# A change to a kernel

A Trainium2 kernel in Tile. Each change is traced through the code before it is run; then its result is given, and at the end why.

## The inputs

From the reference program:

~~~python
D_MODEL = 1024
BATCH = 1
SEQ = 512
DEPTH = 2
N_META = 16
CHUNK = 64
SUB = 16
RET_HEADS = 4
RET_DK = 128
RET_DV = 128
GLA_HEADS = 4
GLA_DK = 64
GLA_DV = 128
GLA_GATE_RANK = 16
GLA_TAU = 16.0
D_FF = 2816
CONV_W = 3
ROPE_BASE = 10000.0
EPS = 1e-6
RET_QK = RET_HEADS * RET_DK
RET_V = RET_HEADS * RET_DV
GLA_QK = GLA_HEADS * GLA_DK
GLA_V = GLA_HEADS * GLA_DV
D_MIX = RET_V + GLA_V
IN_SPLITS = (RET_QK, RET_QK, RET_V, RET_V, GLA_QK, GLA_QK, GLA_V, GLA_V, GLA_GATE_RANK)
IN_WIDTH = 2 * RET_QK + 2 * RET_V + 2 * GLA_QK + 2 * GLA_V + GLA_GATE_RANK
kernel_name = "hybrid_retention_gla_convffn"
_drawn_inputs = setup_inputs
def setup_inputs(seed: int = 0) -> dict:
    key = jax.random.key(seed)
    ks = jax.random.split(key, 18)
    nrm = lambda k, shape, s: jax.random.normal(k, shape, jnp.float32) * s
    gain = lambda k, shape: 1.0 + 0.02 * jax.random.normal(k, shape, jnp.float32)
    return {
        "x": nrm(ks[0], (BATCH, SEQ, D_MODEL), 1.0),
        "meta_tokens": nrm(ks[1], (N_META, D_MODEL), 1.0),
        "pre_mix_norm": gain(ks[2], (DEPTH, D_MODEL)),
        "w_in": nrm(ks[3], (DEPTH, D_MODEL, IN_WIDTH), D_MODEL ** -0.5),
        "gla_gate_w2": nrm(ks[4], (DEPTH, GLA_GATE_RANK, GLA_QK), GLA_GATE_RANK ** -0.5),
        "gla_gate_b": nrm(ks[5], (DEPTH, GLA_QK), 0.1),
        "ret_norm_w": gain(ks[6], (DEPTH, RET_V)),
        "gla_norm_w": gain(ks[7], (DEPTH, GLA_V)),
        "w_out": nrm(ks[8], (DEPTH, D_MIX, D_MODEL), D_MIX ** -0.5),
        "post_mix_norm": gain(ks[9], (DEPTH, D_MODEL)),
        "pre_ffn_norm": gain(ks[10], (DEPTH, D_MODEL)),
        "ffn_up": nrm(ks[11], (DEPTH, D_MODEL, 2 * D_FF), D_MODEL ** -0.5),
        "ffn_conv_w": nrm(ks[12], (DEPTH, CONV_W, 2 * D_FF), CONV_W ** -0.5),
        "ffn_conv_b": nrm(ks[13], (DEPTH, 2 * D_FF), 0.02),
        "ffn_down": nrm(ks[14], (DEPTH, D_FF, D_MODEL), D_FF ** -0.5),
        "post_ffn_norm": gain(ks[15], (DEPTH, D_MODEL)),
    }
def setup_inputs(seed=0):
    import zlib
    import numpy as np
    out = dict(_drawn_inputs(seed))
    spreads = {}
    factors = {'ret_norm_w': 2.885, 'gla_norm_w': 3.08, 'post_ffn_norm': 2.822}
    for name, (base, spread) in spreads.items():
        noise = np.random.default_rng([zlib.crc32(name.encode()), seed]).standard_normal(out[name].shape)
        drawn = base * np.exp(spread * noise) if base else spread * noise
        out[name] = __import__('jax').numpy.asarray(drawn.astype(out[name].dtype))
    for name, factor in factors.items():
        out[name] = (out[name] * factor).astype(out[name].dtype)
    return out
~~~

## The kernel

This version passes the check below.

~~~python
import math
from contextlib import ExitStack
import concourse.bass as bass
import concourse.tile as tile
from concourse import mybir
from concourse._compat import with_exitstack
F16 = mybir.dt.float16
F32 = mybir.dt.float32
U8 = mybir.dt.uint8
AF = mybir.ActivationFunctionType
ALU = mybir.AluOpType
P = 128
NMETA = 16
SEQ = 512
L = NMETA + SEQ
D = 1024
KD = D // P
DEPTH = 2
INW = 3600
DFF = 2816
KF = DFF // P
NH = 4
EPS = 1e-6
TAU = 16.0
ROPE_BASE = 10000.0
CHUNKS = [(0, 128), (128, 128), (256, 128), (384, 128), (512, 16)]
SPLIT = 256
LEVELS = [64, 32, 16, 8, 4, 2, 1]
WX = [400, 272, 144, 16]
SX = 8.0
SW = 128.0
SA = 8.0
IXW = 1.0 / (SX * SW)
IW = 1.0 / SW
IAW = 1.0 / (SA * SW)
C_RQ, C_RK, C_RV, C_RG, C_GQ, C_GK, C_GV, C_GR, C_GA = 0, 512, 1024, 1536, 2048, 2304, 2560, 3072, 3584
R_PRE, R_POST, R_PREF, R_POSTF, R_RET, R_GLA, R_GB = 0, 16, 32, 48, 64, 72, 80
NROW = 84
class Block:
    def __init__(self, kern, src, nk, cols, width, tag):
        self.kern, self.src, self.nk, self.cols, self.width = kern, src, nk, cols, width
        self.tag = tag
        self.done = False
    def fetch(self):
        if self.done:
            return
        self.done = True
        nc = self.kern.nc
        n = sum(w for _, w in self.cols)
        st = self.kern.stage.tile([P, self.nk * n], F32, tag="stage", name="st")
        stv = st.rearrange("p (k c) -> p k c", k=self.nk)
        off = 0
        for c0, w in self.cols:
            nc.sync.dma_start(stv[:, :, off : off + w], self.src[:, c0 : c0 + w].rearrange("(k p) c -> p k c", p=P))
            off += w
        self.units = []
        for o in range(0, n, self.width):
            w = min(self.width, n - o)
            u = self.kern.wpool.tile([P, 2, self.nk, w], F16, tag="unit", name="unit")
            s = stv[:, :, o : o + w]
            nc.scalar.activation(u[:, 0], s, AF.Copy, scale=SW)
            nc.vector.scalar_tensor_tensor(out=u[:, 1], in0=s, scalar=SW, in1=u[:, 0], op0=ALU.mult, op1=ALU.subtract)
            self.units.append(u)
class Kern:
    def __init__(self, ctx, tc, a):
        self.tc, self.nc, self.a = tc, tc.nc, a
        nc = self.nc
        pool = lambda name, bufs, **kw: ctx.enter_context(tc.tile_pool(name=name, bufs=bufs, **kw))
        self.const = pool("const", 1)
        self.stage = pool("stage", 2)
        self.wpool = pool("wpool", 12)
        self.gen = pool("gen", 42)
        self.small = pool("small", 4)
        self.pmm = pool("pmm", 3, space=bass.MemoryType.PSUM)
        self.pmx = pool("pmx", 5, space=bass.MemoryType.PSUM)
        self.bg = []
    def spawn(self, gen):
        self.bg.append(gen)
    def tick(self, n=1):
        for _ in range(n):
            while self.bg:
                gen = self.bg.pop(0)
                try:
                    next(gen)
                except StopIteration:
                    continue
                self.bg.append(gen)
                break
    def drain(self):
        while self.bg:
            self.tick()
    def g(self, shape, dt=F32, name="g"):
        return self.gen.tile(shape, dt, tag="g", name=name)
    def sm(self, shape, name, dt=F32, bufs=None):
        return self.small.tile(shape, dt, tag=name, name=name, **({"bufs": bufs} if bufs else {}))
    def mm(self, shape, name="mm"):
        return self.pmm.tile(shape, F32, tag="mm", name=name)
    def mx(self, shape, name="mx"):
        return self.pmx.tile(shape, F32, tag="mx", name=name)
    def constants(self):
        nc, a, c = self.nc, self.a, self.const
        self.ident = c.tile([P, P], F32, name="ident")
        nc.sync.dma_start(self.ident, a["c_ident"])
        rows = [self.g([P, P], F32, "rows") for i in range(5)]
        r0 = rows[0]
        for nm, off in (("pre_mix_norm", R_PRE), ("post_mix_norm", R_POST), ("pre_ffn_norm", R_PREF), ("post_ffn_norm", R_POSTF),
                        ("ret_norm_w", R_RET), ("gla_norm_w", R_GLA), ("gla_gate_b", R_GB)):
            n = 2 * a[nm].shape[1] // P
            nc.scalar.dma_start(r0[off : off + n, :], a[nm].rearrange("l (t p) -> (l t) p", p=P))
        nc.scalar.dma_start(rows[1][:88, :], a["ffn_conv_b"].rearrange("l (t p) -> (l t) p", p=P))
        cw = a["ffn_conv_w"].rearrange("l i (t p) -> (l i t) p", p=P)
        for i in range(3):
            nc.scalar.dma_start(rows[2 + i][:88, :], cw[88 * i : 88 * (i + 1), :])
        pt = self.mx([P, 512], "ptc")
        nc.tensor.transpose(pt[:, :NROW], r0[:NROW, :], self.ident[:NROW, :NROW])
        for i in range(4):
            nc.tensor.transpose(pt[:, 96 + 88 * i : 96 + 88 * (i + 1)], rows[1 + i][:88, :], self.ident[:88, :88])
        self.par = c.tile([P, NROW], F32, name="par")
        nc.vector.tensor_copy(self.par, pt[:, :NROW])
        self.cvec = c.tile([P, 4 * 88], F32, name="cvec")
        nc.vector.tensor_copy(self.cvec, pt[:, 96 : 96 + 352])
        self.pars = c.tile([P, 48], F32, name="pars")
        nc.vector.tensor_scalar(out=self.pars, in0=self.par[:, 0:48], scalar1=SX, scalar2=None, op0=ALU.mult)
        self.ones = c.tile([P, P], F32, name="ones")
        nc.gpsimd.memset(self.ones, 1.0)
        self.mhalf = c.tile([P, 8], F32, name="mhalf")
        nc.gpsimd.memset(self.mhalf, -0.5)
    def mixer_constants(self):
        nc, a, c = self.nc, self.a, self.const
        self.cosT = c.tile([P, L], F32, name="cosT")
        self.sinT = c.tile([P, L], F32, name="sinT")
        self.dtab = c.tile([P, NH, L], F32, name="dtab")
        self.mask = c.tile([P, len(LEVELS), 64], U8, name="mask")
        mf = self.g([P, len(LEVELS), 64], F32, "maskf")
        nc.sync.dma_start(mf, a["c_mask"].rearrange("p (l c) -> p l c", l=len(LEVELS)))
        nc.gpsimd.tensor_copy(out=self.mask, in_=mf)
        nc.sync.dma_start(self.cosT, a["c_cos"])
        nc.sync.dma_start(self.sinT, a["c_sin"])
        nc.sync.dma_start(self.dtab, a["c_decay"].rearrange("p (h t) -> p h t", h=NH))
    def rstd(self, ss, n, scale, eps, w=P):
        nc = self.nc
        t = self.sm([P, 8], "rs_t")
        r = self.sm([P, 8], "rs_r")
        nc.vector.tensor_scalar(out=t[:w, :n], in0=ss, scalar1=scale, scalar2=eps, op0=ALU.mult, op1=ALU.add)
        nc.gpsimd.tensor_tensor(out=r[:w, :n], in0=t[:w, :n], in1=self.mhalf[:w, :n], op=ALU.pow)
        return r
    def split(self, dst, src, n0, n1):
        self.nc.scalar.activation(dst[:, 0, n0:n1], src, AF.Copy)
        self.nc.vector.tensor_tensor(out=dst[:, 1, n0:n1], in0=src, in1=dst[:, 0, n0:n1], op=ALU.subtract)
    def token_rstd(self, acc, n0, n1):
        nc = self.nc
        n = n1 - n0
        nk = next(i for i in range(1, 9) if n % i == 0 and n // i <= P)
        w = n // nk
        st = self.mx([P, 8], "nst")
        for i in range(nk):
            nc.tensor.matmul(st[:w, i : i + 1], acc[:, i * w : (i + 1) * w], self.ones[:, :1], start=True, stop=True)
        r = self.rstd(st[:w, :nk], nk, 1.0 / D, EPS, w)
        bc = self.mx([P, 272], "nbc")
        for i in range(nk):
            dg = self.sm([P, P], "ndg")
            nc.vector.tensor_scalar(out=dg[:w, :w], in0=self.ident[:w, :w], scalar1=r[:w, i : i + 1], scalar2=None, op0=ALU.mult)
            nc.tensor.matmul(bc[:, i * w : (i + 1) * w], self.ones[:w, :], dg[:w, :w], start=True, stop=True)
        return bc
    def sumsq(self, acc, k, src, n, last):
        nc = self.nc
        if k == 0:
            nc.scalar.activation(acc[:, :n], src, AF.Square)
        else:
            sq = self.sm([P, 272], "sq", bufs=3)
            nc.scalar.activation(sq[:, :n], src, AF.Square)
            eng = nc.vector if last else nc.gpsimd
            eng.tensor_tensor(out=acc[:, :n], in0=acc[:, :n], in1=sq[:, :n], op=ALU.add)
    def post_norm(self, m, acc, n0, n1, rpost):
        nc = self.nc
        n = n1 - n0
        bc = self.token_rstd(acc, n0, n1)
        acc2 = self.sm([P, 272], "acc", bufs=4)
        for k in range(KD):
            t = self.sm([P, 272], "tmp")
            nc.vector.scalar_tensor_tensor(out=t[:, :n], in0=m[k][:, n0:n1], scalar=self.par[:, rpost + k : rpost + k + 1],
                                           in1=bc[:, :n], op0=ALU.mult, op1=ALU.mult)
            nc.gpsimd.tensor_tensor(out=self.h[:, k, n0:n1], in0=self.h[:, k, n0:n1], in1=t[:, :n], op=ALU.add)
            self.sumsq(acc2, k, self.h[:, k, n0:n1], n, True)
        return acc2
    def pre_norm(self, acc2, xh, n0, n1, rpre):
        nc = self.nc
        n = n1 - n0
        bc = self.token_rstd(acc2, n0, n1)
        for k in range(KD):
            t = self.sm([P, 272], "tmp")
            nc.vector.scalar_tensor_tensor(out=t[:, :n], in0=self.h[:, k, n0:n1], scalar=self.pars[:, rpre + k : rpre + k + 1],
                                           in1=bc[:, :n], op0=ALU.mult, op1=ALU.mult)
            self.split(xh[k], t[:, :n], n0, n1)
    def product(self, ps, units, rhs, n0, n1, m=P, first=True, last=True):
        nc = self.nc
        n = n1 - n0
        tot = len(units)
        for i, (u, k, x) in enumerate(zip(units, range(tot), rhs)):
            w, kk = u
            st, sp = first and i == 0, last and i == tot - 1
            nc.tensor.matmul(ps[:m, :n], w[:, 0, kk, :m], x[:, 0, n0:n1], start=st, stop=False)
            nc.tensor.matmul(ps[:m, :n], w[:, 0, kk, :m], x[:, 1, n0:n1], start=False, stop=False)
            nc.tensor.matmul(ps[:m, :n], w[:, 1, kk, :m], x[:, 0, n0:n1], start=False, stop=sp)
    def load_x(self):
        nc, a = self.nc, self.a
        self.xh = [self.g([P, 2, L], F16, "xh") for _ in range(KD)]
        self.h = self.const.tile([P, KD, L], F32, name="h")
        ss = self.const.tile([P, 8], F32, name="ss")
        nc.vector.memset(ss, 1.0)
        xs, ys = [], []
        for t, (c0, w) in enumerate(CHUNKS):
            xt = self.wpool.tile([P, D], F32, tag="unit", name="xt")
            if t == 0:
                nc.sync.dma_start(xt[:NMETA, :], a["meta_tokens"])
                nc.sync.dma_start(xt[NMETA:, :], a["x"][0, : P - NMETA, :])
            else:
                nc.sync.dma_start(xt[:w, :], a["x"][0, c0 - NMETA : c0 - NMETA + w, :])
            xs.append(xt)
        for t, (c0, w) in enumerate(CHUNKS):
            y = self.wpool.tile([P, D], F32, tag="unit", name="yt")
            nc.scalar.activation(y[:w], xs[t][:w], AF.Square, accum_out=ss[:w, t : t + 1])
            r = self.rstd(ss[:, t : t + 1], 1, 1.0 / D, EPS)
            nc.vector.tensor_scalar(out=y[:w], in0=xs[t][:w], scalar1=r[:w, 0:1], scalar2=None, op0=ALU.mult)
            ys.append(y)
        groups = [(0, 2, 0, 256), (2, 5, 256, 528)]
        for t0, t1, n0, n1 in groups:
            for k in range(KD):
                pt = self.mx([P, 272], "ptx")
                for t in range(t0, t1):
                    c0, w = CHUNKS[t]
                    nc.tensor.transpose(pt[:, c0 - n0 : c0 - n0 + w], ys[t][:w, k * P : (k + 1) * P], self.ident[:w, :w])
                n = n1 - n0
                nc.scalar.activation(self.xh[k][:, 0, n0:n1], pt[:, :n], AF.Copy, scale=self.pars[:, R_PRE + k : R_PRE + k + 1])
                nc.vector.scalar_tensor_tensor(out=self.xh[k][:, 1, n0:n1], in0=pt[:, :n], scalar=self.pars[:, R_PRE + k : R_PRE + k + 1],
                                               in1=self.xh[k][:, 0, n0:n1], op0=ALU.mult, op1=ALU.subtract)
        self.xs = xs
    def raw_h(self):
        nc = self.nc
        for t0, t1, n0, n1 in [(0, 2, 0, 256), (2, 5, 256, 528)]:
            for k in range(KD):
                if k % 4 == 0:
                    yield
                pt = self.mx([P, 272], "pth")
                for t in range(t0, t1):
                    c0, w = CHUNKS[t]
                    nc.tensor.transpose(pt[:, c0 - n0 : c0 - n0 + w], self.xs[t][:w, k * P : (k + 1) * P], self.ident[:w, :w])
                nc.scalar.activation(self.h[:, k, n0:n1], pt[:, : n1 - n0], AF.Copy)
    def plan(self):
        a = self.a
        self.blocks, self.key = [], {}
        def add(key, *args):
            self.key[key] = len(self.blocks)
            self.blocks.append(Block(self, *args))
        for l in range(DEPTH):
            w = a["w_in"][l]
            add((l, "ga"), w, KD, [(C_GA, 16)], 128, "u")
            for nm, c0, n in (("gk", C_GK, 1), ("gq", C_GQ, 1), ("gv", C_GV, 2)):
                for i in range(n):
                    add((l, nm, i), w, KD, [(c0 + 256 * i, 256)], 128, "u")
            two = lambda nm, c0, i: add((l, nm, i), w, KD, [(c0 + 256 * i, 256)], 128, "u")
            for nm, c0 in (("rk", C_RK), ("rq", C_RQ), ("rv", C_RV)):
                two(nm, c0, 0)
            two("gr", C_GR, 0)
            two("gr", C_GR, 1)
            two("rg", C_RG, 0)
            for nm, c0 in (("rk", C_RK), ("rq", C_RQ), ("rv", C_RV), ("rg", C_RG)):
                two(nm, c0, 1)
            for i in range(4):
                add((l, "out", i), a["w_out"][l], KD, [(256 * i, 256)], 128, "u")
            for i in range(KF // 2):
                add((l, "upa", i), a["ffn_up"][l], KD, [(256 * i, 256)], 128, "u")
                add((l, "upg", i), a["ffn_up"][l], KD, [(DFF + 256 * i, 256)], 128, "u")
            if l < DEPTH - 1:
                for i in range(4):
                    for kk, nk in ((0, 8), (8, 8), (16, 6)):
                        add((l, "dn", i, kk), a["ffn_down"][l][kk * P : (kk + nk) * P], nk, [(256 * i, 256)], 128, "u")
            else:
                for i in range(2):
                    for kk in range(0, KF, 2):
                        add((l, "dn", i, kk), a["ffn_down"][l][kk * P : (kk + 2) * P], 2, [(512 * i, 512)], 512, "u")
        self.ahead = 4
    def block(self, *key):
        i = self.key[key]
        for j in range(i, min(len(self.blocks), i + self.ahead)):
            self.blocks[j].fetch()
        return self.blocks[i].units
    def project(self, u, evac, half, m=P):
        n0, n1 = ((0, SPLIT), (SPLIT, L))[half]
        ps = self.mm([P, 272], "pj")
        self.product(ps, [(u, k) for k in range(KD)], self.xh, n0, n1, m=m)
        evac(ps[:m, : n1 - n0], n0, n1)
    def vt_evac(self, vt):
        return lambda ps, n0, n1: self.nc.scalar.activation(vt[:, n0:n1], ps, AF.Copy, scale=IXW)
    def v_natural(self, vt):
        nc = self.nc
        vn = self.g([P, 4, P], F32, "vn")
        vnt = self.sm([16, P], "vnt", bufs=6)
        pt = self.mx([P, 4, P], "ptv")
        pt2 = self.mx([P, P], "ptv2")
        for j in range(4):
            nc.tensor.transpose(pt[:, j, :], vt[:, j * P : (j + 1) * P], self.ident)
        nc.tensor.transpose(pt2[:16, :], vt[:, 512:528], self.ident)
        nc.scalar.activation(vn, pt, AF.Copy)
        nc.scalar.activation(vnt, pt2[:16, :], AF.Copy)
        return lambda j: vn[:, j, :] if j < 4 else vnt
    def head_out(self, blocks, vn, wcol, gate, merged, ret):
        nc = self.nc
        o = self.mx([P, 4, P], "o")
        o2 = self.mx([P, P], "o2")
        for i in range(5):
            wi = CHUNKS[i][1]
            dst = o[:, i, :] if i < 4 else o2[:wi, :]
            for j in range(i + 1):
                wj = CHUNKS[j][1]
                nc.tensor.matmul(dst, blocks(j, i)[:wj], vn(j), start=j == 0, stop=j == i)
        yield
        mv = self.sm([P, 5, 2], "mv")
        nc.gpsimd.memset(mv[:, 4, :], 1.0)
        for i in range(5):
            wi = CHUNKS[i][1]
            src = o[:, i, :] if i < 4 else o2[:wi, :]
            st = self.sm([P, 6], "bst", bufs=8)
            nc.vector.bn_stats(out=st[:wi], in_=src)
            nc.vector.bn_aggr(out=mv[:wi, i, :], in_=st[:wi])
        if ret:
            r = self.rstd(mv[:, :, 1], 5, 1.0, EPS)
        else:
            q = self.sm([P, 5], "ms")
            nc.vector.tensor_tensor(out=q, in0=mv[:, :, 0], in1=mv[:, :, 0], op=ALU.mult)
            nc.vector.tensor_tensor(out=q, in0=q, in1=mv[:, :, 1], op=ALU.add)
            r = self.rstd(q, 5, 1.0, EPS * 64.0)
        yield
        on = self.g([P, 4, P], F32, "on")
        ont = self.sm([16, P], "ont", bufs=2)
        onv = lambda i: on[:, i, :] if i < 4 else ont
        for i in range(5):
            wi = CHUNKS[i][1]
            src = o[:, i, :] if i < 4 else o2[:wi, :]
            if ret:
                nc.vector.tensor_scalar(out=onv(i), in0=src, scalar1=mv[:wi, i, 0:1], scalar2=r[:wi, i : i + 1],
                                        op0=ALU.subtract, op1=ALU.mult)
            else:
                nc.vector.tensor_scalar(out=onv(i), in0=src, scalar1=r[:wi, i : i + 1], scalar2=None, op0=ALU.mult)
        while gate[0] is None:
            yield
        for t0, t1, n0, n1 in [(0, 2, 0, SPLIT), (2, 5, SPLIT, L)]:
            yield
            pt = self.mx([P, 272], "pto")
            for t in range(t0, t1):
                c0, w = CHUNKS[t]
                nc.tensor.transpose(pt[:, c0 - n0 : c0 - n0 + w], onv(t), self.ident[:w, :w])
            t = self.sm([P, 272], "tmp")
            n = n1 - n0
            nc.vector.scalar_tensor_tensor(out=t[:, :n], in0=pt[:, :n], scalar=self.par[:, wcol : wcol + 1], in1=gate[0][:, n0:n1],
                                           op0=ALU.mult, op1=ALU.mult)
            self.split(merged, t[:, :n], n0, n1)
    def rope(self, ps, dst, n0, n1):
        nc = self.nc
        n = n1 - n0
        b = self.sm([P, 272], "tmp")
        nc.vector.tensor_tensor(out=dst[:, n0:n1], in0=ps, in1=self.cosT[:, n0:n1], op=ALU.mult)
        nc.vector.tensor_tensor(out=b[0:64, :n], in0=ps[64:128], in1=self.sinT[64:128, n0:n1], op=ALU.mult)
        nc.vector.tensor_tensor(out=b[64:128, :n], in0=ps[0:64], in1=self.sinT[0:64, n0:n1], op=ALU.mult)
        nc.gpsimd.tensor_tensor(out=dst[:, n0:n1], in0=dst[:, n0:n1], in1=b[:, :n], op=ALU.add)
    def ret_scores(self, hd, kT, qT, res):
        nc = self.nc
        pa, pb, pc = self.g([P, L], F32, "pa"), self.g([P, 400], F32, "pb"), self.g([P, 432], F32, "pc")
        tiles = [pa, pb, pc[:, 0:272], pc[:, 272:416], pc[:, 416:432]]
        for j in range(5):
            c0, w = CHUNKS[j]
            for n0 in range(c0, L, 272):
                n1 = min(L, n0 + 272)
                ps = self.mx([P, 272], "rs")
                nc.tensor.matmul(ps[:w, : n1 - n0], kT[:, c0 : c0 + w], qT[:, n0:n1], start=True, stop=True)
                nc.vector.tensor_tensor(out=tiles[j][:w, n0 - c0 : n1 - c0], in0=ps[:w, : n1 - n0], in1=self.dtab[:w, hd, n0 - c0 : n1 - c0], op=ALU.mult)
            yield
        res["sc"] = lambda j, i: tiles[j][:, CHUNKS[i][0] - CHUNKS[j][0] : CHUNKS[i][0] - CHUNKS[j][0] + CHUNKS[i][1]]
    def gla_decay(self, l, gaT, pr, res):
        nc = self.nc
        col = R_GB + 2 * l + pr
        bias = self.par[:, col : col + 1]
        nb = self.g([P, L], F32, "nl")
        e = self.g([P, L], F32, "ne")
        for n0, n1 in ((0, SPLIT), (SPLIT, L)):
            z = self.mx([P, 272], "z")
            zz = z[:, : n1 - n0]
            nc.tensor.matmul(zz, self.w2[:, pr * P : (pr + 1) * P], gaT[:, n0:n1], start=True, stop=True)
            nc.scalar.activation(e[:, n0:n1], zz, AF.Abs, bias=bias)
            nc.vector.tensor_scalar(out=nb[:, n0:n1], in0=zz, scalar1=bias, scalar2=0.0, op0=ALU.add, op1=ALU.min)
        yield
        nc.scalar.activation(e, e, AF.Exp, scale=-1.0)
        nc.scalar.activation(e, e, AF.Ln, bias=1.0)
        nc.vector.tensor_tensor(out=nb, in0=nb, in1=e, op=ALU.subtract)
        cum = res["cum"] = self.g([P, L], F32, "cum")
        for c0, w in CHUNKS:
            nc.vector.tensor_tensor_scan(out=cum[:, c0 : c0 + w], data0=self.ones[:, :w], data1=nb[:, c0 : c0 + w], initial=0.0,
                                         op0=ALU.mult, op1=ALU.add)
        yield
    def gla_scores(self, kT, qT, cum, res):
        nc = self.nc
        dg = [self.g([P, 4, P], F32, "dg") for _ in range(2)]
        dt = self.sm([16, 2, 16], "dgt", bufs=2)
        idb = self.ident[:, None, :].to_broadcast([P, 4, P])
        for h in range(2):
            hs = slice(64 * h, 64 * h + 64)
            ps = self.mx([P, 4, P], "d0")
            for c in range(4):
                nc.tensor.matmul(ps[:, c, :], kT[hs, c * P : (c + 1) * P], qT[hs, c * P : (c + 1) * P], start=True, stop=True)
            nc.vector.tensor_tensor(out=dg[h], in0=ps, in1=idb, op=ALU.mult)
            ptl = self.mx([P, 16], "ptl")
            nc.tensor.matmul(ptl[:16, :], kT[hs, 512:528], qT[hs, 512:528], start=True, stop=True)
            nc.vector.tensor_tensor(out=dt[:, h], in0=ptl[:16], in1=self.ident[:16, :16], op=ALU.mult)
        yield
        for li, lv in enumerate(LEVELS):
            n = L if lv <= 8 else 512
            nb = n // (2 * lv)
            v = lambda t: t.rearrange("p (b two l) -> p b two l", two=2, l=lv)
            arg = self.g([P, n], F32, "arg")
            cv, av = v(cum[:, :n]), v(arg)
            ref = cv[:, :, 0, lv - 1 : lv].to_broadcast([P, nb, lv])
            nc.vector.tensor_tensor(out=av[:, :, 0, :], in0=ref, in1=cv[:, :, 0, :], op=ALU.subtract)
            nc.vector.tensor_tensor(out=av[:, :, 1, :], in0=cv[:, :, 1, :], in1=ref, op=ALU.subtract)
            nc.scalar.activation(arg, arg, AF.Exp, scale=1.0 / TAU)
            nc.vector.tensor_tensor(out=av[:, :, 0, :], in0=av[:, :, 0, :], in1=v(kT[:, :n])[:, :, 0, :], op=ALU.mult)
            nc.gpsimd.tensor_tensor(out=av[:, :, 1, :], in0=av[:, :, 1, :], in1=v(qT[:, :n])[:, :, 1, :], op=ALU.mult)
            x = self.g([P, 2, n], F16, "lvx")
            self.split(x, arg, 0, n)
            for h in range(2):
                pb = self.mx([P, 512], "lps")
                ps, pst = pb[:, :256].rearrange("p (c t) -> p c t", c=4), pb[:16, 256:264]
                hs = slice(64 * h, 64 * h + 64)
                for c in range(5 if lv <= 8 else 4):
                    c0, w = CHUNKS[c]
                    keys = [x[hs, i, c0 : c0 + w] for i in range(2)]
                    qs = [v(x[hs, i, c0 : c0 + w])[:, :, 1, :] for i in range(2)]
                    dst = ps[:, c, :] if c < 4 else pst
                    nc.tensor.matmul(dst, keys[0], qs[0], start=True, stop=False)
                    nc.tensor.matmul(dst, keys[0], qs[1], start=False, stop=False)
                    nc.tensor.matmul(dst, keys[1], qs[0], start=False, stop=True)
                if lv == 64:
                    nc.vector.copy_predicated(dg[h][:, :, 64:128], self.mask[:, li, None, :].to_broadcast([P, 4, 64]), ps)
                else:
                    o4 = dg[h].rearrange("p c (b two l) -> p c b two l", two=2, l=lv)[:, :, :, 1, :]
                    m4 = self.mask[:, li, None, :].rearrange("p o (b l) -> p o b l", l=lv).to_broadcast([P, 4, 64 // lv, lv])
                    nc.vector.copy_predicated(o4, m4, ps.rearrange("p c (b l) -> p c b l", l=lv))
                if lv <= 8:
                    o4 = dt[:, h].rearrange("p (b two l) -> p b two l", two=2, l=lv)[:, :, 1, :]
                    m4 = self.mask[:16, li, :8].rearrange("p (b l) -> p b l", l=lv)
                    nc.vector.copy_predicated(o4, m4, pst.rearrange("p (b l) -> p b l", l=lv))
            yield
        ex = self.g([P, L], F32, "ex")
        nc.scalar.activation(ex, cum, AF.Exp, scale=1.0 / TAU)
        ek = self.g([P, 512], F32, "ek")
        c4 = cum[:, :512].rearrange("p (c s) -> p c s", c=4)
        nc.vector.tensor_tensor(out=ek.rearrange("p (c s) -> p c s", c=4), in0=c4[:, :, P - 1 : P].to_broadcast([P, 4, P]), in1=c4, op=ALU.subtract)
        nc.scalar.activation(ek, ek, AF.Exp, scale=1.0 / TAU)
        nc.gpsimd.tensor_tensor(out=ek, in0=ek, in1=kT[:, :512], op=ALU.mult)
        kx = self.g([P, 2, 512], F16, "kx")
        self.split(kx, ek, 0, 512)
        yield
        qa, qb = self.g([P, 400], F32, "qa"), self.g([P, 432], F32, "qb")
        qx = [qa, qb[:, 0:272], qb[:, 272:416], qb[:, 416:432]]
        for j in range(4):
            nq = min(P, WX[j])
            nc.vector.tensor_tensor(out=qx[j][:, :nq], in0=qT[:, P * (j + 1) : P * (j + 1) + nq], in1=ex[:, P * (j + 1) : P * (j + 1) + nq], op=ALU.mult)
        for j in (2, 1, 0):
            tot = ex[:, P * (j + 2) - 1 : P * (j + 2)]
            nc.vector.tensor_scalar(out=qx[j][:, P:], in0=qx[j + 1], scalar1=tot, scalar2=None, op0=ALU.mult)
        qha, qhb = self.g([P, 2, 400], F16, "qha"), self.g([P, 2, 432], F16, "qhb")
        self.split(qha, qa, 0, 400)
        self.split(qhb, qb, 0, 432)
        qh = [qha, qhb[:, :, 0:272], qhb[:, :, 272:416], qhb[:, :, 416:432]]
        yield
        xs = []
        for h in range(2):
            hs = slice(64 * h, 64 * h + 64)
            row = []
            for j in range(4):
                ps = self.mx([P, 400], "xps")
                wj = WX[j]
                k2 = [kx[hs, i, j * P : (j + 1) * P] for i in range(2)]
                q2 = [qh[j][hs, i, :] for i in range(2)]
                nc.tensor.matmul(ps[:, :wj], k2[0], q2[0], start=True, stop=False)
                nc.tensor.matmul(ps[:, :wj], k2[0], q2[1], start=False, stop=False)
                nc.tensor.matmul(ps[:, :wj], k2[1], q2[0], start=False, stop=True)
                if j < 2:
                    xt = self.g([P, 400 if j == 0 else 432], F32, "xsc")
                t = xt[:, :wj] if j < 2 else xt[:, 272:416] if j == 2 else xt[:, 416:432]
                nc.scalar.activation(t, ps[:, :wj], AF.Copy)
                row.append(t)
            xs.append(row)
            yield
        def blocks(h):
            def f(j, i):
                if i == j:
                    return dg[h][:, j, :] if j < 4 else dt[:, h, :]
                b = P * (i - j - 1)
                return xs[h][j][:, b : b + CHUNKS[i][1]]
            return f
        res["sc"] = [blocks(0), blocks(1)]
    def mixer(self, l):
        nc = self.nc
        self.merged = [self.g([P, 2, L], F16, "merged") for _ in range(KD)]
        self.w2 = self.g([16, 256], F32, "w2")
        nc.sync.dma_start(self.w2, self.a["gla_gate_w2"][l])
        out, vnat, gates = {}, {}, {("gr", h): [None] for h in range(4)} | {("rg", h): [None] for h in range(4)}
        tiles = [("ga", 0)]
        tiles += [(nm, h) for nm, n in (("gk", 2), ("gq", 2), ("gv", 4)) for h in range(n)]
        tiles += [(nm, h) for nm in ("rk", "rq", "rv") for h in range(2)]
        tiles += [("gr", h) for h in range(4)] + [("rg", 0), ("rg", 1)]
        tiles += [(nm, h) for nm in ("rk", "rq", "rv", "rg") for h in range(2, 4)]
        def evac(nm, h):
            def f(ps, n0, n1):
                if (nm, h) not in out:
                    out[nm, h] = self.g([16, L] if nm == "ga" else [P, L], F32, nm)
                t = out[nm, h]
                if nm in ("rk", "rq"):
                    self.rope(ps, t, n0, n1)
                else:
                    nc.scalar.activation(t[:, n0:n1], ps, AF.Silu if nm in gates_n else AF.Copy, scale=IXW)
            return f
        gates_n = ("gr", "rg")
        def gla(pr):
            res = {}
            yield from self.gla_decay(l, out["ga", 0], pr, res)
            yield from self.gla_scores(out["gk", pr], out["gq", pr], res["cum"], res)
            for h in range(2):
                hd = 2 * pr + h
                while ("gv", hd) not in vnat:
                    yield
                yield from self.head_out(res["sc"][h], vnat["gv", hd], R_GLA + 4 * l + hd, gates["gr", hd], self.merged[4 + hd], False)
        def ret(hd):
            res = {}
            yield from self.ret_scores(hd, out["rk", hd], out["rq", hd], res)
            while ("rv", hd) not in vnat:
                yield
            yield from self.head_out(res["sc"], vnat["rv", hd], R_RET + 4 * l + hd, gates["rg", hd], self.merged[hd], True)
        def vtr(key):
            vnat[key] = self.v_natural(out[key])
            yield
        def done(nm, h):
            if (nm, h) == ("gq", 1):
                self.spawn(gla(0))
                self.spawn(gla(1))
            elif nm in ("gv", "rv"):
                self.spawn(vtr((nm, h)))
            elif nm == "rq":
                self.spawn(ret(h))
            elif nm in gates_n:
                gates[nm, h][0] = out[nm, h]
        lead = 6
        seq = [(t, 0) for t in tiles[:lead]] + [(t, 1) for t in tiles[:lead]] + [(t, hf) for t in tiles[lead:] for hf in range(2)]
        for (nm, h), half in seq:
            u = self.block(l, *((nm,) if nm == "ga" else (nm, h // 2)))[h % 2 if nm != "ga" else 0]
            self.project(u, evac(nm, h), half, m=16 if nm == "ga" else P)
            if half:
                done(nm, h)
            self.tick()
        self.drain()
    def halves(self, l):
        return ((0 if l < DEPTH - 1 else 14, SPLIT), (SPLIT, L))
    def out_proj(self, l):
        nc = self.nc
        m = [self.g([P, L], F32, "m") for _ in range(KD)]
        xh = [self.g([P, 2, L], F16, "xh") for _ in range(KD)]
        order = [4, 5, 6, 7, 0, 1, 2, 3]
        for n0, n1 in self.halves(l):
            acc = self.sm([P, 272], "acc", bufs=4)
            for ct in range(KD):
                u = self.block(l, "out", ct // 2)[ct % 2]
                ps = self.mm([P, 272], "po")
                self.product(ps, [(u, k) for k in order], [self.merged[k] for k in order], n0, n1)
                nc.scalar.activation(m[ct][:, n0:n1], ps[:, : n1 - n0], AF.Copy, scale=IW)
                self.sumsq(acc, ct, m[ct][:, n0:n1], n1 - n0, ct == KD - 1)
            acc2 = self.post_norm(m, acc, n0, n1, R_POST + 8 * l)
            self.pre_norm(acc2, xh, n0, n1, R_PREF + 8 * l)
        self.xh = xh
    def ffn_up(self, l):
        nc = self.nc
        base = 0 if l < DEPTH - 1 else 14
        lo = 0 if l < DEPTH - 1 else NMETA
        av = []
        us = {}
        def conv(u, c, col):
            ci = lambda i: 88 + (l * 3 + i) * 44 + col
            nc.vector.tensor_scalar(out=c[:, lo:L], in0=u[:, 2 + lo : 2 + L], scalar1=self.cvec[:, ci(2) : ci(2) + 1],
                                    scalar2=self.cvec[:, l * 44 + col : l * 44 + col + 1], op0=ALU.mult, op1=ALU.add)
            for i in (1, 0):
                nc.vector.scalar_tensor_tensor(out=c[:, lo:L], in0=u[:, i + lo : i + L], scalar=self.cvec[:, ci(i) : ci(i) + 1],
                                               in1=c[:, lo:L], op0=ALU.mult, op1=ALU.add)
        def one(key, i, s, half):
            n0, n1 = self.halves(l)[half]
            unit = self.block(l, key, i)[s]
            if half == 0:
                u = self.g([P, 2 + L], F32, "u")
                if l < DEPTH - 1:
                    nc.gpsimd.memset(u[:, 0:2], 0.0)
                us[(key, i, s)] = u
            u = us[(key, i, s)]
            ps = self.mm([P, 272], "pu")
            self.product(ps, [(unit, k) for k in range(KD)], self.xh, n0, n1)
            nc.scalar.activation(u[:, 2 + n0 : 2 + n1], ps[:, : n1 - n0], AF.Copy, scale=IXW)
        def finish(i, s):
            col = 2 * i + s
            ca = self.g([P, L], F32, "ca")
            cg = self.g([P, L], F32, "cg")
            conv(us.pop(("upa", i, s)), ca, col)
            conv(us.pop(("upg", i, s)), cg, KF + col)
            nc.scalar.activation(ca[:, lo:], ca[:, lo:], AF.Gelu_apprx_tanh)
            nc.vector.scalar_tensor_tensor(out=cg[:, lo:], in0=ca[:, lo:], scalar=SA, in1=cg[:, lo:], op0=ALU.mult, op1=ALU.mult)
            t = self.g([P, 2, L], F16, "ffa")
            self.split(t, cg[:, lo:], lo, L)
            av.append(t)
        lead = 3
        pairs = [(i, x) for i in range(KF // 2) for x in range(2)]
        for half in range(2):
            for i, x in pairs[:lead]:
                one("upa", i, x, half)
                one("upg", i, x, half)
        for i, x in pairs[:lead]:
            finish(i, x)
        for i, x in pairs[lead:]:
            for half in range(2):
                one("upa", i, x, half)
                one("upg", i, x, half)
            finish(i, x)
        return av
    def ffn_down(self, l, av):
        nc = self.nc
        m = [self.g([P, L], F32, "m") for _ in range(KD)]
        xh = [self.g([P, 2, L], F16, "xh") for _ in range(KD)]
        accs = [self.sm([P, 272], "acc", bufs=4) for _ in range(2)]
        hv = ((0, SPLIT), (SPLIT, L))
        for g in range(2):
            for half, (n0, n1) in enumerate(hv):
                for ct in range(4 * g, 4 * g + 4):
                    ps = self.mm([P, 272], "pd")
                    units = []
                    for kk, nk in ((0, 8), (8, 8), (16, 6)):
                        u = self.block(l, "dn", ct // 2, kk)[ct % 2]
                        units += [(u, k) for k in range(nk)]
                    self.product(ps, units, av, n0, n1)
                    nc.scalar.activation(m[ct][:, n0:n1], ps[:, : n1 - n0], AF.Copy, scale=IAW)
                    self.sumsq(accs[half], ct, m[ct][:, n0:n1], n1 - n0, ct == KD - 1)
                if g == 1:
                    acc2 = self.post_norm(m, accs[half], n0, n1, R_POSTF + 8 * l)
                    self.pre_norm(acc2, xh, n0, n1, R_PRE + 8 * (l + 1))
        self.xh = xh
    def last_down(self, l, av):
        nc = self.nc
        gbc = [self.g([P, 512], F32, "gbc") for _ in range(2)]
        for i in range(2):
            nc.gpsimd.dma_start(gbc[i], self.a["post_ffn_norm"][l : l + 1, 512 * i : 512 * (i + 1)].to_broadcast([P, 512]))
        ys = [[self.g([P, 512], F32, "yo") for _ in range(2)] for _ in range(4)]
        ss = self.sm([P, 8], "sso", bufs=1)
        def part(i, toks):
            pss = [self.mm([P, 512], "pl") for _ in toks]
            for k in range(KF):
                u = self.block(l, "dn", i, k // 2 * 2)[0]
                for ps, t in zip(pss, toks):
                    c0 = NMETA + P * t
                    xa, xb = av[k][:, 0, c0 : c0 + P], av[k][:, 1, c0 : c0 + P]
                    nc.tensor.matmul(ps, xa, u[:, 0, k % 2, :], start=k == 0, stop=False)
                    nc.tensor.matmul(ps, xa, u[:, 1, k % 2, :], start=False, stop=False)
                    nc.tensor.matmul(ps, xb, u[:, 0, k % 2, :], start=False, stop=k == KF - 1)
            for ps, t in zip(pss, toks):
                nc.vector.tensor_scalar(out=ys[t][i], in0=ps, scalar1=IAW, scalar2=None, op0=ALU.mult)
                sq = self.g([P, 512], F32, "sqo")
                nc.scalar.activation(sq, ys[t][i], AF.Square, accum_out=ss[:, 2 * t + i : 2 * t + i + 1])
        def final(t):
            c0 = NMETA + P * t
            s = self.sm([P, 1], "sst")
            nc.vector.tensor_tensor(out=s, in0=ss[:, 2 * t : 2 * t + 1], in1=ss[:, 2 * t + 1 : 2 * t + 2], op=ALU.add)
            r = self.rstd(s, 1, 1.0 / D, EPS)
            for i in range(2):
                sl = slice(512 * i, 512 * (i + 1))
                hp = self.mx([P, 4, P], "hp")
                for k in range(4):
                    nc.tensor.transpose(hp[:, k, :], self.h[:, 4 * i + k, c0 : c0 + P], self.ident)
                y = ys[t][i]
                nc.vector.scalar_tensor_tensor(out=y, in0=y, scalar=r[:, 0:1], in1=gbc[i], op0=ALU.mult, op1=ALU.mult)
                nc.vector.tensor_tensor(out=y, in0=y, in1=hp.rearrange("p a b -> p (a b)"), op=ALU.add)
                nc.sync.dma_start(self.a["out"][0, P * t : P * (t + 1), sl], y)
        part(0, (0, 1, 2, 3))
        part(1, (0, 1))
        final(0)
        final(1)
        part(1, (2,))
        final(2)
        part(1, (3,))
        final(3)
    def run(self):
        self.plan()
        self.constants()
        self.load_x()
        self.mixer_constants()
        for l in range(DEPTH):
            if l == 0:
                self.spawn(self.raw_h())
            self.mixer(l)
            self.out_proj(l)
            av = self.ffn_up(l)
            if l < DEPTH - 1:
                self.ffn_down(l, av)
            else:
                self.last_down(l, av)
@with_exitstack
def hybrid_trunk(ctx: ExitStack, tc: tile.TileContext, a):
    Kern(ctx, tc, a).run()
_INS = ["x", "meta_tokens", "pre_mix_norm", "w_in", "gla_gate_w2", "gla_gate_b", "ret_norm_w", "gla_norm_w", "w_out",
        "post_mix_norm", "pre_ffn_norm", "ffn_up", "ffn_conv_w", "ffn_conv_b", "ffn_down", "post_ffn_norm"]
def _constants():
    import numpy as np
    c = {"c_ident": np.eye(P, dtype=np.float32)}
    half = 64
    inv = (ROPE_BASE ** (-(np.arange(half, dtype=np.float32) / np.float32(half)).astype(np.float64))).astype(np.float32)
    ang = (inv[:, None] * np.arange(L, dtype=np.float32)[None, :]).astype(np.float64)
    cos, sin = np.cos(ang) * IXW, np.sin(ang) * IXW
    c["c_cos"] = np.concatenate([cos, cos]).astype(np.float32)
    c["c_sin"] = np.concatenate([sin, -sin]).astype(np.float32)
    diff = np.arange(L)[None, :] - np.arange(P)[:, None]
    dec = np.zeros((P, NH, L))
    for h in range(NH):
        dec[:, h, :] = np.where(diff >= 0, np.exp(np.log(1.0 - 2.0 ** (-5.0 - h)) * np.maximum(diff, 0)), 0.0) * 128 ** -0.5
    c["c_decay"] = dec.reshape(P, NH * L).astype(np.float32)
    s = np.arange(P)[:, None]
    masks = []
    for lv in LEVELS:
        b = np.arange(64)[None, :] // lv
        masks.append((s // (2 * lv) == b) & (s % (2 * lv) < lv))
    c["c_mask"] = np.concatenate(masks, axis=1).astype(np.float32)
    return c
def kernel(**inputs):
    import numpy as np
    import concourse.bacc as bacc
    from concourse.bass_utils import run_bass_kernel_spmd
    nc = bacc.Bacc("TRN2", target_bir_lowering=False, num_devices=1)
    arrays, a = {}, {}
    src = {n: np.ascontiguousarray(inputs[n]) for n in _INS}
    src.update(_constants())
    for n, v in src.items():
        arrays[f"in_{n}"] = v
        a[n] = nc.dram_tensor(f"in_{n}", v.shape, mybir.dt.from_np(v.dtype), kind="ExternalInput").ap()
    a["out"] = nc.dram_tensor("out_0", (1, SEQ, D), F32, kind="ExternalOutput").ap()
    with tile.TileContext(nc) as tc:
        hybrid_trunk(tc, a)
    r = run_bass_kernel_spmd(nc, [arrays], core_ids=[0])
    return r.results[0]["out_0"]
~~~

## The check

Each version is built for the chip and then run in the instruction-level simulator with its race detector on. The run must end, and the outputs must be finite and agree with the reference within bounds. A version can fail by a data race, a semaphore race, a deadlock, NaN or inf, wrong values, a read of memory that it has not written, or a refusal by the build. The simulator fills memory that was never written with NaN and refuses most reads of bytes that still belong to an earlier tile. Tile gives a tile its slot at its first write; tiles of one tag take their slots in the order in which the code first writes them, while other ready work may be reordered; a deadlock over slots is found when the kernel is built.

## Change 1, to the kernel above

~~~diff
--- before.py
+++ after.py
@@ -69,7 +69,7 @@
         self.const = pool("const", 1)
         self.stage = pool("stage", 2)
         self.wpool = pool("wpool", 12)
-        self.gen = pool("gen", 42)
+        self.gen = pool("gen", 40)
         self.small = pool("small", 4)
         self.pmm = pool("pmm", 3, space=bass.MemoryType.PSUM)
         self.pmx = pool("pmx", 5, space=bass.MemoryType.PSUM)
@@ -259,12 +259,11 @@
                 for i in range(n):
                     add((l, nm, i), w, KD, [(c0 + 256 * i, 256)], 128, "u")
             two = lambda nm, c0, i: add((l, nm, i), w, KD, [(c0 + 256 * i, 256)], 128, "u")
-            for nm, c0 in (("rk", C_RK), ("rq", C_RQ), ("rv", C_RV)):
+            for i in range(2):
+                for nm, c0 in (("rk", C_RK), ("rq", C_RQ), ("rv", C_RV)):
+                    two(nm, c0, i)
+            for nm, c0 in (("gr", C_GR), ("rg", C_RG)):
                 two(nm, c0, 0)
-            two("gr", C_GR, 0)
-            two("gr", C_GR, 1)
-            two("rg", C_RG, 0)
-            for nm, c0 in (("rk", C_RK), ("rq", C_RQ), ("rv", C_RV), ("rg", C_RG)):
                 two(nm, c0, 1)
             for i in range(4):
                 add((l, "out", i), a["w_out"][l], KD, [(256 * i, 256)], 128, "u")
@@ -304,7 +303,7 @@
         nc.scalar.activation(vn, pt, AF.Copy)
         nc.scalar.activation(vnt, pt2[:16, :], AF.Copy)
         return lambda j: vn[:, j, :] if j < 4 else vnt
-    def head_out(self, blocks, vn, wcol, gate, merged, ret):
+    def head_out(self, blocks, vn, wcol, gate, slot, ret):
         nc = self.nc
         o = self.mx([P, 4, P], "o")
         o2 = self.mx([P, P], "o2")
@@ -332,7 +331,7 @@
             r = self.rstd(q, 5, 1.0, EPS * 64.0)
         yield
         on = self.g([P, 4, P], F32, "on")
-        ont = self.sm([16, P], "ont", bufs=2)
+        ont = self.sm([16, P], "ont", bufs=8)
         onv = lambda i: on[:, i, :] if i < 4 else ont
         for i in range(5):
             wi = CHUNKS[i][1]
@@ -344,6 +343,7 @@
                 nc.vector.tensor_scalar(out=onv(i), in0=src, scalar1=r[:wi, i : i + 1], scalar2=None, op0=ALU.mult)
         while gate[0] is None:
             yield
+        merged = self.merged[slot] = self.g([P, 2, L], F16, "merged")
         for t0, t1, n0, n1 in [(0, 2, 0, SPLIT), (2, 5, SPLIT, L)]:
             yield
             pt = self.mx([P, 272], "pto")
@@ -501,15 +501,14 @@
         res["sc"] = [blocks(0), blocks(1)]
     def mixer(self, l):
         nc = self.nc
-        self.merged = [self.g([P, 2, L], F16, "merged") for _ in range(KD)]
+        self.merged = [None] * KD
         self.w2 = self.g([16, 256], F32, "w2")
         nc.sync.dma_start(self.w2, self.a["gla_gate_w2"][l])
         out, vnat, gates = {}, {}, {("gr", h): [None] for h in range(4)} | {("rg", h): [None] for h in range(4)}
         tiles = [("ga", 0)]
         tiles += [(nm, h) for nm, n in (("gk", 2), ("gq", 2), ("gv", 4)) for h in range(n)]
-        tiles += [(nm, h) for nm in ("rk", "rq", "rv") for h in range(2)]
-        tiles += [("gr", h) for h in range(4)] + [("rg", 0), ("rg", 1)]
-        tiles += [(nm, h) for nm in ("rk", "rq", "rv", "rg") for h in range(2, 4)]
+        tiles += [(nm, 2 * i + j) for i in range(2) for nm in ("rk", "rq", "rv") for j in range(2)]
+        tiles += [(nm, h) for nm in ("gr", "rg") for h in range(4)]
         def evac(nm, h):
             def f(ps, n0, n1):
                 if (nm, h) not in out:
@@ -529,13 +528,13 @@
                 hd = 2 * pr + h
                 while ("gv", hd) not in vnat:
                     yield
-                yield from self.head_out(res["sc"][h], vnat["gv", hd], R_GLA + 4 * l + hd, gates["gr", hd], self.merged[4 + hd], False)
+                yield from self.head_out(res["sc"][h], vnat["gv", hd], R_GLA + 4 * l + hd, gates["gr", hd], 4 + hd, False)
         def ret(hd):
             res = {}
             yield from self.ret_scores(hd, out["rk", hd], out["rq", hd], res)
             while ("rv", hd) not in vnat:
                 yield
-            yield from self.head_out(res["sc"], vnat["rv", hd], R_RET + 4 * l + hd, gates["rg", hd], self.merged[hd], True)
+            yield from self.head_out(res["sc"], vnat["rv", hd], R_RET + 4 * l + hd, gates["rg", hd], hd, True)
         def vtr(key):
             vnat[key] = self.v_natural(out[key])
             yield
~~~

### Trace

1. The diff, hunk by hunk.
   - Pool `gen` (tag `g`) drops from 42 slots to 40.
   - `plan` reorders blocks: rk, rq, rv for i=0, then for i=1, then gr 0, 1 and rg 0, 1.
   - `head_out` takes `slot` instead of a tile.
   - `ont` gets 8 buffers instead of 2.
   - `merged` is created inside `head_out`, after the gate wait.
   - `mixer` starts with `[None] * KD`.
   - The `tiles` list puts all rk, rq, rv before every gate.
   - The two callers pass `4 + hd` and `hd`.

2. Do `plan` and `tiles` still agree? Tiles after gv are rk0, rk1, rq0, rq1, rv0, rv1, rk2, rk3, rq2, rq3, rv2, rv3, gr0..3, rg0..3. Each block holds two heads, so the block order is rk0, rq0, rv0, rk1, rq1, rv1, gr0, gr1, rg0, rg1, which is the `plan` order. For `gr`, `two(nm, c0, 0)` then `two(nm, c0, 1)` run inside the loop over names. The fetch order matches use.

3. Is `self.merged` complete before use? `self.drain()` ends only when `bg` is empty, so all eight `head_out` calls have run. Slots are 0..3 from `ret` and 4..7 from `gla`. `out_proj` reads `self.merged[k]` afterwards. The name `merged` is local and `split(merged, ...)` writes both column ranges, 0:256 and 256:528. A slot is given at first write in any case, so moving the `g()` call does not by itself change when slots are taken. This closes.

4. `ont`: eight tiles of [16, P] F32, 512 B each, so six more buffers add 3 KiB. Gen loses two slots of 2112 B (padded, a little more). The net is small or negative, so the SBUF sum hardly moves.

5. How many gen slots are alive in the mixer of layer 0? The scheduler is `tick()`, one generator step per projection half. Ticks are numbered from 1. The twelve lead halves are ticks 1-12, and `raw_h` has finished by then. `gq1` half 1 is tick 11, which spawns gla(0) and gla(1), called G0 and G1. R0..R3 are the `ret` generators, V the `vtr` of gv, W the `vtr` of rv. A `vtr` that ends costs no tick, because `StopIteration` leads to `continue`.

6. Round robin by hand.
   - 11: G0 decay a. 12: G1 decay a. 13: G0 decay b. 14: V0. 15: G1 decay b. 16: G0 diagonal. 17: V1. 18: G1 diagonal. 19: V2. 20: G0 level 64. 21: V3. 22: G1 level 64. 23: G0 level 32. 24 (rq0 done, R0 spawned): G1 level 32.
   - 25: G0 level 16. 26: R0 j=0. 27: G1 level 16. 28: G0 level 8. 29: R1 j=0. 30: R0 j=1. 31: G1 level 8. 32: W0. 33: G0 level 4. 34: R1 j=1. 35: W1.
   - 36 (rq2 done): R0 j=2. 37: G1 level 4. 38 (rq3 done): G0 level 2. 39 (rv2 half 0): R1 j=2. 40 (rv2 half 1): R2 j=0. 41 (rv3 half 0): R0 j=3. 42: G1 level 2. The step R0 j=4 comes only at tick 48.

7. Live gen tiles after tick 40:
   - `xh`: 8, read by every projection up to rg3.
   - gk0, gk1, gq0, gq1: 4, read in the levels and by `ek` and `qx`.
   - `cum` 2 and `dg` 4: 6.
   - `vn` of gv0..3: 4, as no gla head has reached `head_out`.
   - rk0..3 and rq0..3: 8. R0 and R1 still have key chunks left, and R2 and R3 have hardly begun.
   - `vn` of rv0, rv1: 2. Raw rv2: 1, since its W2 has not run.
   - R0 `pa, pb, pc`: 3. R1: 3. R2 `pa`: 1.
   
   The sum is 8+4+6+4+8+2+1+3+3+1 = 40. `w2`, ga, `nl`, `ne`, raw gv and raw rv0, rv1 are released. Every slot is taken.

8. The next gen tile is rv3, first written by the evacuation of its half 0 at tick 41: `out[nm, h] = self.g(...)`. It is number 41. Can any holder let go without a gen slot that comes after rv3, given that ready work may be reordered?
   - `xh` ends after rg3, whose projections go through tag `mm` (3 slots). rv3's own evacuation cannot run, the mm slots fill, and later projections stop.
   - rk0 and rq0 end with R0 j=4, which needs an `rs` tile of tag `mx`. First writes of `mx` keep code order, and before it stand the `lps` tiles of G1 level 2 (tick 42). Their matmuls read `lvx`, split from `arg`; both are gen tiles behind rv3.
   - Raw rv2 ends with W2 at tick 46, whose `ptv` is also an `mx` tile behind that `lps`, and whose `vn` needs a gen slot.
   - gk, gq, `cum` and `dg` of G0 and G1 need level 1, and those of G1 level 2 before it, with `arg` and `lvx`.
   - `vn` of gv0..3, `vn` of rv0/rv1 and the R0/R1 score tiles end in `head_out`, behind the same `mx` tiles.
   
   R0 j=3 can run, since `pc` already has its slot, but it releases nothing. The circle is closed.

9. Does the same count leave the earlier order sound? At tick 41 that order has rk/rq for two heads only: 8+4+6+4+4+2+3+3 = 34, plus gr0..3, rg0 and rg1, giving 40. The `arg` and `lvx` of the level step reach 42, exactly its pool. The count agrees with the old constant. The new order wants 41 for rv3 alone, then 43 with `arg` and `lvx` at tick 42, so even the old 42 would be short there.

10. Remaining places. Later the eight gate tiles come on top of this: at rg3's first write, program order asks for about 45. `rstd`, the transposes and the operands of `head_out` are unchanged, so engine and memory rules are untouched. Putting the gates last also blocks each gla generator at `while gate[0] is None` if it gets there early, but `drain` runs after all gates are set, so that Python loop ends.

11. Weighing. The data flow, names and fetch order are sound, so wrong values or unwritten reads are not expected. The slot count is exceeded on every schedule at rv3's first write in layer 0, and each holder's release lies behind it through the gen or `mx` order. The forecast is a deadlock over slots, found when the kernel is built.

Verdict before the run: it deadlocks (chance of passing: 4 in 100).

### Result

The version deadlocked.

~~~text
DeadlockException: Deadlock detected!
Tile mv_3287 (needed by I-3288, InstMemset from kernel.py::318) is waiting for a slot of tag 'mv' (without tag= or offset=, a tile's tag is its name) of pool 'small' (bufs=4); all of that tag's slots are held by mv_2985, mv_3046, mv_3220, mv_3266.
Tile rv_2235 (needed by I-2236, InstActivation from kernel.py::520) is waiting for a slot of tag 'g' of pool 'gen' (bufs=40); all of that tag's slots are held by cum_760, cum_841, dg_873, dg_874, dg_958, dg_959, gk_356, gk_399, gq_450, gq_497, pa_1446, pa_1625, pa_2201, pb_1447, pb_1626, pc_1448, pc_1627, rk_1012, rk_1121, rk_1699, rk_1816, rq_1238, rq_1373, rq_1936, rq_2011, rv_2170, vn_1018, vn_1127, vn_1780, vn_1942, vn_792, vn_921, xh_110, xh_111, xh_112, xh_113, xh_114, xh_115, xh_116, xh_117.
Tile unit_2809 (needed by I-2810, InstActivation from kernel.py::61) is waiting for a slot of tag 'unit' (without tag= or offset=, a tile's tag is its name) of pool 'wpool' (bufs=12); all of that tag's slots are held by unit_1668, unit_1671, unit_1905, unit_1908, unit_2139, unit_2142, unit_2313, unit_2316, unit_2495, unit_2498, unit_2674, unit_2677.
Tile pj_2355 (needed by I-2356, InstMatmult from kernel.py::202) is waiting for a slot of tag 'mm' of pool 'pmm' (bufs=3); all of that tag's slots are held by pj_2210, pj_2240, pj_2319.
Tile st_3644 (needed by I-3645, InstDMACopy from kernel.py::54) is waiting for a slot of tag 'stage' of pool 'stage' (bufs=2); all of that tag's slots are held by st_2807, st_3580.
If the tiles on a line above must be live at the same time, raise bufs= for their tag or give some of them another tag.
  line 745, in kernel: with tile.TileContext(nc) as tc:
~~~

## Trying a fix

Steps 7 and 8 found this fault. `rv_2235` is rv3, the 41st `gen` tile; the 40 holders match step 7's list, including `rv_2170` and `pa_2201`. A repair must advance the waiting generators before a second pair of retention heads adds its tiles.

~~~diff
--- before.py
+++ after.py
@@ -552,4 +552,6 @@
         seq = [(t, 0) for t in tiles[:lead]] + [(t, 1) for t in tiles[:lead]] + [(t, hf) for t in tiles[lead:] for hf in range(2)]
         for (nm, h), half in seq:
+            if half == 0 and (nm, h) in (("rk", 2), ("gr", 0)):
+                self.tick(64)
             u = self.block(l, *((nm,) if nm == "ga" else (nm, h // 2)))[h % 2 if nm != "ga" else 0]
             self.project(u, evac(nm, h), half, m=16 if nm == "ga" else P)
~~~

Before rk2 the extra ticks peak at 36 `gen` tiles, level `arg` and `lvx` included, then leave 20. The second pair peaks near 35 and leaves 22; eight gates and eight merged tiles bound the rest at 38 of 40. Six `ont` wait against 8 slots. The main risk is tag `mx`: two heads holding `o` and `o2` plus one transient tile fill exactly 5. No space is added, and the finite ticks cannot loop forever. Chance of passing: 88 in 100.

The patched version passed the check.

The run confirms that the repaired order builds and passes; the peaks of 36, 35 and 38 and the `mx` count were not read off it, neither pump was tested alone, and the patched version was not run on a chip. The patch cures the fault: the live tiles fall while 40 slots and the new order stay. It gives up some interleaving of generator steps with projections in code order. The try's "must" is too strong: advancing the generators is one repair, and the `tiles` and `plan` order is another place to mend.

## Why change 1 failed

The deciding rule stands under "The check": tiles of one tag are first written in code order, so a tile that finds no free slot also holds back every later tile of its tag. Before change 1, only two heads' rk and rq tiles were live at those ticks, and the pool had 42 slots, so `ret` steps could still finish and release theirs.

On a chip. The build stops while the instructions are being ordered, so no program exists and nothing reaches a chip.

The trace in hindsight. The forecast was right, by the real cause. Steps 6 to 8 decided it, and they hold. Step 4 gives a `gen` slot as 2112 B, but the widest tile of tag `g` is `u`, [P, 2 + L] in F32, which is 2120 B before padding; the SBUF conclusion does not change. The result settles that no holder could let go by reordering. Step 9's 42 for the earlier order is the count at that point; the trace does not count that order's later ticks, and that the version passed is what shows that they fit. Its claim that 42 slots would also fall short in the new order, and step 10's "about 45", were not run. The patched version shows that the new order fits 40 slots once the generators are advanced first.

To carry over. When projections are reordered or a shared pool shrinks under round-robin generators, count the live tiles of the tag at each first write, and check that some holder can be released without a later tile of that tag, or a tile of any other tag whose first write is queued behind it.
